# A change to a kernel

A Trainium2 kernel in Tile. Each change is traced through the code before it is run; then its result is given, and at the end why.

## The inputs

From the reference program:

~~~python
D_MODEL = 2048
BATCH = 1
SEQ = 256
DEPTH = 1
PLE_DIM = 256
MIX_WIDTH = D_MODEL
N_HEADS = 8
QK_NOPE_DIM = 128
QK_ROPE_DIM = 64
V_HEAD_DIM = 128
QK_HEAD_DIM = QK_NOPE_DIM + QK_ROPE_DIM
Q_LORA = 512
KV_LORA = 256
ATTN_WIDTH = N_HEADS * V_HEAD_DIM
ROPE_THETA = 10000.0
Q_BLOCK = 128
SSM_WIDTH = MIX_WIDTH - ATTN_WIDTH
SSM_GROUP = 16
SSM_GROUPS = SSM_WIDTH // SSM_GROUP
SSM_STATE = 64
DT_MIN = 1e-3
DT_MAX = 1e-1
N_IN = Q_LORA + KV_LORA + QK_ROPE_DIM + SSM_WIDTH
D_FF = int(math.ceil((8 * D_MODEL / 3) / 256) * 256)
EPS = 1e-6
kernel_name = "hybrid_mla_s5_parallel_heads"
_first_inputs = setup_inputs
_narrow_inputs = setup_inputs
~~~

The reference program's inputs, by name, type and shape:

~~~text
x: float32 [1, 256, 2048]
p: float32 [1, 1, 256, 256]
positions: int32 [1, 256]
g_mix_norm: float32 [1, 2048]
w_in: float32 [1, 2048, 1856]
g_q_lora: float32 [1, 512]
w_uq: float32 [1, 512, 1536]
g_kv_lora: float32 [1, 256]
w_ukv: float32 [1, 256, 2048]
g_q_head: float32 [1, 192]
g_k_head: float32 [1, 192]
lam_re: float32 [1, 64, 64]
lam_im: float32 [1, 64, 64]
log_dt: float32 [1, 64]
b_re: float32 [1, 64, 64, 16]
b_im: float32 [1, 64, 64, 16]
c_re: float32 [1, 64, 16, 64]
c_im: float32 [1, 64, 16, 64]
d_skip: float32 [1, 64, 16]
w_glu: float32 [1, 1024, 1024]
b_glu: float32 [1, 1024]
g_out_attn: float32 [1, 1024]
g_out_ssm: float32 [1, 1024]
w_o: float32 [1, 2048, 2048]
g_ffn_norm: float32 [1, 2048]
w_gate: float32 [1, 2048, 5632]
w_up: float32 [1, 2048, 5632]
w_down: float32 [1, 5632, 2048]
g_ple_norm: float32 [1, 2048]
w_ple_gate: float32 [1, 2048, 2048]
w_ple_proj: float32 [1, 256, 2048]
~~~

## The kernel

This version passes the check below. Parts that the changes do not touch are left out, as marked.

~~~python
import math
from collections import deque
from contextlib import ExitStack
import numpy as np
import concourse.bass as bass
import concourse.tile as tile
from concourse import mybir
from concourse._compat import with_exitstack
F32 = mybir.dt.float32
F32R = mybir.dt.float32r
I32 = mybir.dt.int32
AF = mybir.ActivationFunctionType
ALU = mybir.AluOpType
AX = mybir.AxisListType
D = 2048
TOK = 256
NH = 8
DFF = 5632
EPS = 1e-6
TWO_PI = 2.0 * math.pi
INV_2PI = 1.0 / TWO_PI
MAGIC = 12582912.0
# ... lines 23 to 27 left out
PI_F = 3.1415925
SIN_SCALE = 6.283185
G_MIX, G_QL, G_KVL, G_OA, G_OS, G_FFN, G_PLE, B_GLU, G_QN, G_KN = 0, 16, 20, 22, 30, 38, 54, 70, 78, 79
N_G = 80
C_MASK, C_MEXP, C_A8 = 0, 128, 384
N_C = 392
class Slots:
    def __init__(self, pool, tags):
        self.pool, self.free, self.own = pool, deque(tags), {}
    def try_get(self, shape, name, dtype=F32):
        if not self.free:
            return None
        tag = self.free.popleft()
        t = self.pool.tile(shape, dtype, tag=tag, name=name)
        self.own[id(t)] = (tag, t)
        return t
    def held(self):
        return [x[1].tensor.name for x in self.own.values()]
    def get(self, shape, name, dtype=F32):
        n = 0
        while True:
            t = self.try_get(shape, name, dtype)
            if t is not None:
                return t
            n += 1
            if n > 2000:
                raise RuntimeError(f"no slot for {name}: {self.held()}")
            yield None
    def get_n(self, n, shape, name, dtype=F32):
        k = 0
        while len(self.free) < n:
            k += 1
            if k > 2000:
                raise RuntimeError(f"no {n} slots for {name}: {self.held()}")
            yield None
        return [self.try_get(shape, name, dtype) for _ in range(n)]
    def put(self, *ts):
        for t in ts:
            tag, _ = self.own.pop(id(t))
            self.free.append(tag)
W_AHEAD = 70
AHEAD = {'s5_params': -50, 'x_stats': 50, 'glu_out': -25, 'gate_task': -25, 'norm_task': -100, 'latent_norms': -50, 'z_task': -200, 'head_norms': -200}
class Sched:
    SLACK = 6
    def __init__(self, tc):
        self.tc, self.tasks, self.flags = tc, [], set()
        self.pe = self.dve = self.act = 0.0
    def advance(self, gen):
        a = AHEAD.get(gen.__name__, 0)
        if not a:
            return next(gen)
        with self.tc.high_priority(a):
            return next(gen)
    def add(self, gen, prio=1):
        if prio == 0:
            try:
                while self.advance(gen) is not None:
                    pass
            except StopIteration:
                return
        self.tasks.append([prio, gen])
        self.tasks.sort(key=lambda x: x[0])
    def room(self):
        return self.dve < self.pe + self.SLACK and self.act < self.pe + self.SLACK
    def step(self):
        self.dve = max(self.dve, self.pe - 3.0)
        self.act = max(self.act, self.pe - 3.0)
        for item in list(self.tasks):
            while item[0] == 0 or self.room():
                try:
                    v = self.advance(item[1])
                except StopIteration:
                    self.tasks.remove(item)
                    break
                if v is None:
                    break
    def until(self, flag):
        n = 0
        while flag not in self.flags:
            self.step()
            self.pe += 1.0
            n += 1
            if n > 2000:
                raise RuntimeError(f"{flag} never comes")
class Weights:
    RAW, PART = 5, 3
    def __init__(self, tc, pool, sched):
        self.tc, nc = tc, tc.nc
        self.nc, self.pool, self.sched, self.chunks = nc, pool, sched, []
        self.raw, self.part, self.n_dma, self.n_split = {}, {}, 0, 0
        self.extra, self.native = {}, set()
        self.mixed, self.kept, self.sums = set(), {}, None
    def block(self, w, k0, nk, c0, n):
        ids = []
        for k in range(k0, k0 + nk, 2):
            ids.append(len(self.chunks))
            self.chunks.append((w, k, c0, n))
        return ids
    def later(self, item, n):
        self.extra.setdefault(n, []).append(item)
    def load_to(self, i):
        while self.n_dma <= min(i, len(self.chunks) - 1):
            w, k, c0, n = self.chunks[self.n_dma]
            t = self.pool.tile([128, 2, n], F32, tag="raw", bufs=self.RAW, name="w_raw")
            self.nc.sync.dma_start(
                out=t, in_=w[k * 128:(k + 2) * 128, c0:c0 + n].rearrange("(k p) n -> p k n", p=128)
            )
            self.raw[self.n_dma] = t
            self.n_dma += 1
            for out, in_ in self.extra.pop(self.n_dma, ()):
                self.nc.sync.dma_start(out=out, in_=in_)
    def split_to(self, i):
        while self.n_split <= min(i, len(self.chunks) - 1):
            self.load_to(self.n_split)
            n = self.chunks[self.n_split][3]
            raw = self.raw.pop(self.n_split)
            if self.n_split in self.mixed:
                self.part[self.n_split] = self.mix(self.kept.pop(self.n_split - 1), raw)
                self.n_split += 1
                continue
            if self.n_split + 1 in self.mixed:
                self.kept[self.n_split] = raw
            if self.n_split in self.native:
                self.part[self.n_split] = (raw, None, 0.0)
                self.n_split += 1
                continue
            hi = self.pool.tile([128, 2, n], F32R, tag="w_hi", bufs=self.PART, name="w_hi")
            lo = self.pool.tile([128, 2, n], F32R, tag="w_lo", bufs=self.PART, name="w_lo")
            with self.tc.high_priority(W_AHEAD):
                self.nc.scalar.activation(out=hi, in_=raw, func=AF.Copy)
                self.nc.vector.tensor_tensor(out=lo, in0=raw, in1=hi.bitcast(F32), op=ALU.subtract)
            s = self.sched
            s.act += 2 * n * 0.83e-3 + 0.19
            s.dve = max(s.dve + 2 * n * 1.05e-3 + 0.06, s.act)
            self.part[self.n_split] = (hi, lo, s.dve)
            self.n_split += 1
    def mix(self, g, u):
        V, A, s = self.nc.vector, self.nc.scalar, self.sched
        last, raws, parts = self.sums
        def add(o, a, b):
            V.tensor_tensor(out=o, in0=a, in1=b, op=ALU.add)
        def part(h, l, r):
            A.activation(out=h, in_=r, func=AF.Copy)
            V.tensor_tensor(out=l, in0=r, in1=h.bitcast(F32), op=ALU.subtract)
        with self.tc.high_priority(W_AHEAD):
            add(raws[0][:, 0], g[:, 0], u[:, 0])
            add(raws[0][:, 1], u[:, 0], u[:, 1])
            part(last[:, 0], last[:, 1], u[:, 1])
            add(raws[1][:, 0], raws[0][:, 0], u[:, 1])
            add(raws[1][:, 1], raws[1][:, 0], g[:, 1])
            for r, (h, l) in zip(raws, parts):
                part(h, l, r)
        s.act += 5 * 512 * 0.83e-3 + 3 * 0.19
        s.dve = max(s.dve + 9 * 512 * 1.05e-3 + 0.42, s.act)
        (h0, l0), (h1, l1) = parts
        return ((last[:, 0], last[:, 1]), (h0[:, 0], l0[:, 0]), (h0[:, 1], l0[:, 1]),
                (h1[:, 0], l1[:, 0]), (h1[:, 1], l1[:, 1])), None, s.dve
    def take(self, i):
        self.split_to(i + self.PART - 1)
        self.load_to(i + self.PART - 1 + self.RAW)
        hi, lo, t = self.part.pop(i)
        self.sched.pe = max(self.sched.pe, t)
        return hi, lo
@with_exitstack
def hybrid_layer_kernel(
    ctx: ExitStack,
    tc: tile.TileContext,
    x, xT, pT, pos, gains, grope, prm, bE, b2, c2, dd, cst, eye, ivf, sel,
    w_in, w_uq, w_ukv, w_glu, w_o, w_gate, w_up, w_down, w_ple_gate, w_ple_proj,
    out,
):
    nc = tc.nc
    V, A, T = nc.vector, nc.scalar, nc.tensor
    big = ctx.enter_context(tc.tile_pool(name="big", bufs=1))
    wts = ctx.enter_context(tc.tile_pool(name="wts", bufs=1))
    con = ctx.enter_context(tc.tile_pool(name="con", bufs=1))
    sml = ctx.enter_context(tc.tile_pool(name="sml", bufs=2))
    psa = ctx.enter_context(tc.tile_pool(name="psa", bufs=1, space=bass.MemoryType.PSUM))
    psb = ctx.enter_context(tc.tile_pool(name="psb", bufs=1, space=bass.MemoryType.PSUM))
    dram = ctx.enter_context(tc.tile_pool(name="scratch", bufs=1, space=bass.MemoryType.DRAM))
    S = Slots(big, [f"s{i}" for i in range(39)])
    PP = Slots(psb, [f"pp{i}" for i in range(4)])
    sched = Sched(tc)
    W = Weights(tc, wts, sched)
    blk = {}
    blk["zq"] = W.block(w_in, 0, 16, 0, 512)
    W.native.update(blk["zq"][:2])
    blk["zkv"] = W.block(w_in, 0, 16, 512, 320)
    blk["u"] = [W.block(w_in, 0, 16, 832 + 512 * b, 512) for b in range(2)]
    blk["uq"], blk["ukv"] = [], []
    for g in range(2):
        blk["uq"] += [W.block(w_uq, 0, 4, 384 * b, 384) for b in (2 * g, 2 * g + 1)]
        blk["ukv"] += [W.block(w_ukv, 0, 2, 512 * b, 512) for b in (2 * g, 2 * g + 1)]
    blk["woa"] = []
    for b in (0, 2):
        lo = [W.block(w_o, 0, 4, 512 * c, 512) for c in (b, b + 1)]
        hi = [W.block(w_o, 4, 4, 512 * c, 512) for c in (b, b + 1)]
        blk["woa"].append((lo, hi))
    blk["glu"] = [W.block(w_glu, 0, 8, 512 * b, 512) for b in range(2)]
    blk["wos"] = [W.block(w_o, 8, 8, 512 * b, 512) for b in range(4)]
    blk["gu"] = []
    MIXED = (2, 4, 6)
    for b in range(11):
        ids = []
        for j in range(8):
            ids.append((j, W.block(w_gate, 2 * j, 2, 512 * b, 512)[0], W.block(w_up, 2 * j, 2, 512 * b, 512)[0]))
            if j in (MIXED[1:] if b == 0 else MIXED):
                W.mixed.add(ids[-1][2])
        blk["gu"].append(ids)
    blk["down"] = [W.block(w_down, 0, 44, 512 * b, 512) for b in range(4)]
    blk["pp"] = [W.block(w_ple_proj, 0, 2, 512 * b, 512) for b in range(4)]
    blk["ple"] = [W.block(w_ple_gate, 0, 16, 512 * b, 512) for b in range(4)]
    def wait_get(shape, name, dtype=F32):
        n = 0
        while True:
            t = S.try_get(shape, name, dtype)
            if t is not None:
                return t
            sched.step()
            sched.pe += 1.0
            n += 1
            if n > 2000:
                raise RuntimeError(f"no slot for {name}: {S.held()}")
    def wait_n(n, shape, name, dtype=F32):
        return [wait_get(shape, name, dtype) for _ in range(n)]
    gc = con.tile([128, N_G], F32, name="gc")
    ident = con.tile([128, 128], F32, name="ident")
    id_r = con.tile([128, 128], F32R, name="id_r")
    mask_r = con.tile([128, 128], F32R, name="mask_r")
    ones = con.tile([128, 1], F32, name="ones")
    half_pi = con.tile([128, 1], F32, name="half_pi")
    gqk = con.tile([128, 1], F32, name="gqk")
    half = con.tile([128, 2], F32, name="half")
    b_half = con.tile([128, 8], F32, name="b_half")
    g_os = con.tile([128, 8], F32, name="g_os")
    def stat(name, *dims):
        return con.tile([128, *dims], F32, name=name)
    rx, rx2 = (stat(n, 2) for n in ("rx", "rx2"))
    pk, nat, nat2 = stat("pk", 2, 68), stat("nat", 2, 4), stat("nat2", 2, 4)
    r_a, r_s, r_f, r_p = (stat(n, 2) for n in ("r_a", "r_s", "r_f", "r_p"))
    ss_zk = stat("ss_zk", 2, 2)
    ss_z, ss_kv, ss_kr = ss_zk[:, 0], ss_zk[:, 1], stat("ss_kr", 2)
# ... lines 270 to 276 left out
    def size(ap):
        n = 1
        for d in ap.shape[1:]:
            n *= d
        return n
    def in_psum(*aps):
        return any(a.tensor.name.startswith(("acc", "pp_")) for a in aps)
    def tt(o, a, b, op=ALU.mult):
        V.tensor_tensor(out=o, in0=a, in1=b, op=op)
        sched.dve += size(o) * 1.05e-3 + 0.1
    def ts(o, a, s1, s2=None, op0=ALU.mult, op1=ALU.add):
        V.tensor_scalar(out=o, in0=a, scalar1=s1, scalar2=s2, op0=op0, **({} if s2 is None else {"op1": op1}))
        sched.dve += size(o) * 0.55e-3 + 0.1
    def stt(o, a, s, b, op0=ALU.mult, op1=ALU.add):
        V.scalar_tensor_tensor(out=o, in0=a, scalar=s, in1=b, op0=op0, op1=op1)
        sched.dve += size(o) * 1.05e-3 + 0.1
    def act(o, i, f, **k):
        A.activation(out=o, in_=i, func=f, **k)
        sched.act += size(o) * 0.83e-3 + 0.19 + 0.09 * sum(n in k for n in ("accum_out",))
    def mm(o, a, b, start, stop):
        T.matmul(out=o, lhsT=a, rhs=b, start=start, stop=stop)
    def small(n):
        sched.pe += n
    def rsqrt(o, v, n):
        h = sml.tile([128, n], I32, tag=f"rs_h{n}", name="rs_h")
        z = sml.tile([128, n], F32, tag=f"rs_z{n}", name="rs_z")
        V.tensor_scalar(out=h, in0=v.bitcast(I32), scalar1=1, scalar2=None, op0=ALU.logical_shift_right)
        V.tensor_scalar(out=o.bitcast(I32), in0=h, scalar1=-1.0, scalar2=float(0x5F3759DF), op0=ALU.mult, op1=ALU.add)
        sched.dve += 0.6
        for _ in range(3):
            tt(z, o, o)
            stt(z, z, -0.5, v, ALU.mult, ALU.mult)
            stt(o, z, 1.5, o, ALU.add, ALU.mult)
    def split(hi, lo, src, g=None):
        if g is None:
            act(hi, src, AF.Copy)
            tt(lo, src, hi.bitcast(F32), ALU.subtract)
        else:
            act(hi, src, AF.Copy, scale=g)
            stt(lo, src, g, hi.bitcast(F32), ALU.mult, ALU.subtract)
    def transpose(o, i, idt=None):
        T.transpose(out=o, in_=i, identity=ident if idt is None else idt)
        small(0.11)
    def chunk(cid, accs, lhs, first, last):
        w, k, c0, n = W.chunks[cid]
        wh, wl = W.take(cid)
        if wl is None:
            for kk in range(2):
                for t in range(2):
                    mm(accs[t][:, :n], st["lhs32"][:, k + kk, 128 * t:128 * t + 128], wh[:, kk], first and kk == 0,
                       last and kk == 1)
                sched.pe += 8 * (n * 0.417e-3 + 0.003)
                sched.step()
            return
        for kk, t in ((0, 0), (1, 0), (0, 1), (1, 1)) if last else ((0, 0), (0, 1), (1, 0), (1, 1)):
            ah, al = lhs(k + kk, t)
            mm(accs[t][:, :n], ah, wh[:, kk], first and kk == 0, False)
            mm(accs[t][:, :n], ah, wl[:, kk], False, False)
            mm(accs[t][:, :n], al, wh[:, kk], False, last and kk == 1)
            sched.pe += 3 * (n * 0.417e-3 + 0.003)
            if t == 1:
                sched.step()
    def accs2():
        return [psa.tile([128, 512], F32, tag="acc", bufs=4, name="acc") for _ in range(2)]
    def block(ids, lhs, need=None):
        accs = accs2()
        for i, cid in enumerate(ids):
            if need is not None:
                need(W.chunks[cid][1])
            chunk(cid, accs, lhs, i == 0, i == len(ids) - 1)
        return accs
    def pp_get(name):
        return PP.get([128, 512], "pp_" + name)
    def quarter(pt, i):
        return pt[:, i * 128:i * 128 + 128]
    def splits(*items):
        for hi, lo, src, g in items:
            if g is None:
                act(hi, src, AF.Copy)
            else:
                act(hi, src, AF.Copy, scale=g)
        yield None
        for hi, lo, src, g in items:
            if g is None:
                tt(lo, src, hi.bitcast(F32), ALU.subtract)
            else:
                stt(lo, src, g, hi.bitcast(F32), ALU.mult, ALU.subtract)
    st = {}
    KP = 10
    NWU = 30
    X0, B0, NE = 18, 8, 22
    GATE = "y0"
    def s5_params():
        pr = st["prm"]
        m = st["cs"][:, C_MEXP:C_MEXP + 256]
        a8c = st["cs"][:, C_A8:C_A8 + 8]
        ktab = dram.tile([2, 64, 4, 512], F32, name="ktab")
        ws = yield from S.get_n(4, [128, 4, 256], "wp")
        sub = [w[:, i] for w in ws for i in range(4)]
        lr, dt, xx, th, mg1, mgm, k1, r1, s1, c1, rm, sm, cm, prr, pri, tmp = sub
        NB = 160
        li = pr[:, 256:512]
        act(dt, pr[:, 512:768], AF.Exp)
        ts(lr, pr[:, 0:256], -1e-4, None, ALU.min)
        yield None
        tt(xx, lr, dt)
        tt(th, li, dt)
        tt(r1, xx, m)
        yield None
        act(mg1[:, :NB], xx[:, :NB], AF.Exp)
        act(mgm, r1, AF.Exp)
        ts(k1, th, INV_2PI, MAGIC, ALU.mult, ALU.add)
        ts(k1, k1, -MAGIC, None, ALU.add)
        stt(r1, k1, -P1, th)
        stt(r1, k1, -P2, r1)
        yield None
        stt(r1, k1, -P3, r1)
        stt(r1, k1, -P4, r1)
        tt(rm, r1, m)
        ts(r1, r1, PI_F, -PI_F, ALU.min, ALU.max)
        yield None
        ts(k1, rm, INV_2PI, MAGIC, ALU.mult, ALU.add)
        ts(k1, k1, -MAGIC, None, ALU.add)
        stt(rm, k1, -P1, rm)
        stt(rm, k1, -P2ALL, rm)
        ts(rm, rm, PI_F, -PI_F, ALU.min, ALU.max)
# ... lines 403 to 405 left out
        act(s1[:, :NB], r1[:, :NB], AF.Sin)
        act(c1[:, :NB], c1[:, :NB], AF.Sin, scale=-1.0, bias=half_pi)
        act(sm, rm, AF.Sin)
        act(cm, cm, AF.Sin, scale=-1.0, bias=half_pi)
        yield from rope_prep()
        yield None
# ... lines 412 to 429 left out
        tt(cre, cre, den)
        tt(cim, cim, t2, ALU.subtract)
        tt(prr, mgm, cm)
        tt(cim, cim, den)
        tt(pri, mgm, sm)
        yield None
        ddt = cm[:, 0:128].rearrange("p (i h) -> p i h", h=16)
        nc.gpsimd.dma_start(out=ddt, in_=dd)
        tab = s1.rearrange("p (r n) -> p r n", r=2)
        t3, t4 = c1[:, :128], c1[:, 128:256]
        tt(tab[:, 0], cre[:, :128], prr[:, :128])
        tt(t3, cim[:, :128], pri[:, :128])
        tt(tab[:, 1], cre[:, :128], pri[:, :128])
        tt(tab[:, 0], tab[:, 0], t3, ALU.subtract)
        tt(t4, cim[:, :128], prr[:, :128])
        tt(tab[:, 1], tab[:, 1], t4, ALU.add)
        dtab = dram.tile([2, 2, 128, 64], F32, name="dtab")
        nc.gpsimd.dma_start(out=dtab.rearrange("r q p n -> p r q n"), in_=tab.rearrange("p r (q n) -> p r q n", q=2))
        yield None
        keep = yield from S.get([128, 3, 256], "keep")
        ta, tb, mg4 = (keep[:, i] for i in range(3))
        f4, f8 = lr[:, :32], lr[:, 32:64]
        kk = mg1
        ts(f4, rm[:, 224:256], INV_2PI)
        ts(f8, f4, 8.0, MAGIC, ALU.mult, ALU.add)
        ts(f8, f8, -MAGIC, None, ALU.add)
        stt(f8, f4, 8.0, f8, ALU.mult, ALU.subtract)
        V.tensor_copy(mg4[:, 0:32], mgm[:, 224:256])
        for f, t in ((f8, ta), (f4, tb)):
            t_ = t.rearrange("p (g a) -> p g a", a=8)
            tt(t_, f[:, :, None].to_broadcast([128, 32, 8]), a8c[:, None, :].to_broadcast([128, 32, 8]))
            ts(kk, t, MAGIC, -MAGIC, ALU.add, ALU.add)
            tt(t, t, kk, ALU.subtract)
        st["keep"] = keep
        yield 1
        bc = st["c2"]
        et = yield from S.get([128, 1024], "et")
        while W.n_dma < B0 + 2:
            yield None
        bb = yield from S.get_n(2, [128, 32, 32], "bb")
        for b_ in bb:
            nc.gpsimd.memset(b_, 0.0)
        br2, bi2 = (st["b2"][:, i].rearrange("p (g h) -> p g h", h=16) for i in range(2))
        cb = [c[:, 128:160, None].to_broadcast([128, 32, 16]) for c in (cre, cim)]
# ... lines 474 to 477 left out
        for s in range(2):
            p = slice(64 * s, 64 * s + 64)
            tt(bb[0][p, :, 16 * s:16 * s + 16], e0[p], e1[p], ALU.subtract)
        yield 1
        tt(e0, bi2, cb[0])
        tt(e1, br2, cb[1])
        yield 1
        for s in range(2):
            p = slice(64 * s, 64 * s + 64)
            stt(bb[1][p, :, 16 * s:16 * s + 16], e0[p], -1.0, e1[p], ALU.mult, ALU.subtract)
        yield 1
        S.put(st["b2"], st["prm"], et, *ws[:3])
        st.update(bb=bb, dtab=dtab, ktab=ktab, ddt=ddt, ws3=ws[3],
                  pw=[q[:, 128:256].rearrange("p (l g) -> p g l", l=4)[:, :, :, None] for q in (prr, pri)],
                  cc=[bc[:, i].rearrange("p (g h) -> p g h", h=16) for i in range(2)])
        sched.flags.add("params")
    def cmul(o0, o1, e, a, b):
# ... lines 495 to 499 left out
        yield 1
        tt(o0, o0, e, ALU.subtract)
        yield 1
        tt(e, a[1], b[0])
# ... lines 504 to 506 left out
    def s5_tables(rho):
        while "params" not in sched.flags or rho and GATE not in sched.flags:
            yield None
        dtab, ktab, ddt, bb = (st[n] for n in ("dtab", "ktab", "ddt", "bb"))
        tre, tim, bre, bim = yield from S.get_n(4, [128, 1024], "e")
        n_e = max(W.n_dma + 1, NE)
        for i, t in enumerate((tre, tim)):
            src = bass.AP(tensor=dtab.tensor, offset=dtab.offset + (2 * i + rho) * 8192,
# ... lines 515 to 543 left out
        for l in range(3):
            z, kl = 16 * (3 - l), ks[l // 2][hp, l % 2]
            nc.gpsimd.memset(kl[:, :, 0:z], 0.0)
            nc.gpsimd.tensor_copy(kl[:, :, z:64], k3[:, :, 0:64 - z])
        for i in range(2):
            nc.gpsimd.dma_start(out=ktab[rho, :, 2 * i:2 * i + 2], in_=ks[i][hp].rearrange("p l i e -> p l (i e)"))
        S.put(*ks)
        yield 1
        ef = et.rearrange("p i e -> p (i e)")
        ere, eim = yield from S.get_n(2, [128, 1024], "e")
        while W.n_dma < n_e + 4:
            yield None
        yield from cmul(ere, eim, ef, (tre, tim), (bre, bim))
        S.put(tre, tim, bre, bim, et)
        mt = yield from S.get([128, 16, 64], "mt")
        for ih in range(2):
            for s in range(2):
                src = bass.AP(tensor=ktab.tensor, offset=ktab.offset + ((rho * 2 + ih) * 2 + s) * 16 * 2048,
                              ap=[[512, 4], [2048, 16], [1, 512]])
                nc.gpsimd.dma_start(out=mt[64 * s:64 * s + 64, 8 * ih:8 * ih + 8, :].rearrange("p i e -> p (i e)"),
                                    in_=src)
        if rho == 1:
# ... lines 566 to 569 left out
    def rot_tables(rho):
        while "params" not in sched.flags or rho and GATE not in sched.flags:
            yield None
        ta, tb, mg4 = (st["keep"][:, i] for i in range(3))
        ta, tb = (t.rearrange("p (g a) -> p g a", a=8) for t in (ta, tb))
        g = slice(16 * rho, 16 * rho + 16)
# ... lines 576 to 582 left out
        yield 1
        tt(sf, sf, cf, ALU.subtract)
        yield None
        act(cf, sf, AF.Abs)
        V.memset(d3[:, :, 0:1], 0.0)
        yield 1
        act(cf, cf, AF.Sin, scale=-SIN_SCALE, bias=half_pi)
        act(sf, sf, AF.Sin, scale=SIN_SCALE)
        yield 1
        if rho == 1:
            S.put(st["keep"])
        st["rot", rho] = cf, sf, dc
        sched.flags.add(f"rot{rho}")
    def u_task(s, acc):
# ... lines 597 to 599 left out
        for t in range(2):
            for j in range(2):
                p = slice(64 * j, 64 * j + 64)
                for ih in range(2):
                    act(ud[ih].rearrange("c i r (j h) -> c j r i h", j=4)[:, 3 - 2 * t - j],
                        acc[t][p].rearrange("c (r q i h) -> c q r i h", r=2, q=2, h=16)[:, ih],
                        AF.Copy, scale=rx[p, t:t + 1])
        yield None
        for ih in range(2):
# ... lines 609 to 616 left out
    def s5_half(rho):
        while not {f"um{rho}", f"tab{rho}", f"rot{rho}"} <= sched.flags:
            yield None
        um = st["um", rho]
# ... lines 621 to 720 left out
        act(co, co, AF.Sin, scale=-1.0, bias=half_pi)
# ... lines 722 to 726 left out
    def rope(o, v, base, nh):
        rt = st["rope"]
        tb = [rt["tab"][:, base + i, :, None, :].to_broadcast([128, 2, nh, 32]) for i in range(4)]
        a, b = (rt["tmp"][:, i * 64 * nh:(i + 1) * 64 * nh].rearrange("p (t h d) -> p t h d", t=2, h=nh)
                for i in range(2))
        v1, v2, o1, o2 = v[:, :, :, 0:32], v[:, :, :, 32:64], o[:, :, :, 0:32], o[:, :, :, 32:64]
        tt(o1, v1, tb[0])
        tt(a, v2, tb[1])
        tt(o2, v2, tb[2])
        tt(b, v1, tb[3])
        tt(o1, o1, a, ALU.subtract)
        tt(o2, o2, b, ALU.add)
    def factors():
        v = sml.tile([128, 2, 2], F32, tag="fv2", name="fv")
        r = sml.tile([128, 2, 2], F32, tag="fr", name="fr")
        for i, width in enumerate((512, 256)):
            stt(v[:, i], ss_zk[:, i], 1.0 / width, rx2, ALU.mult, ALU.mult)
        ts(v, v, EPS, None, ALU.add)
        rsqrt(r.rearrange("p i t -> p (i t)"), v.rearrange("p i t -> p (i t)"), 4)
        tt(pk[:, :, 64:66], r.rearrange("p i t -> p t i"), rx[:, :, None].to_broadcast([128, 2, 2]))
    def order(a):
        return a.rearrange("p (c t j) -> p t j c", t=2, j=2)
# ... lines 749 to 789 left out
    def head_norms(g):
        hs = slice(4 * g, 4 * g + 4)
        v = sml.tile([128, 2, 2, 4], F32, tag="vqk", name="vqk")
        rk = sml.tile([128, 2, 2, 4], F32, tag="rk", name="rk")
# ... lines 794 to 806 left out
    def pair_views(b):
        q = qs[b][:, 0:768].rearrange("p (t h d) -> p t h d", t=2, h=2)
        qr = qs[b][:, 768:1024].rearrange("p (t h d) -> p t h d", t=2, h=2)
        k = ks_[b][:, 0:512].rearrange("p (t h d) -> p t h d", t=2, h=2)
        kr = ks_[b][:, 512:768].rearrange("p (t h d) -> p t h d", t=2, h=2)
        return q, qr, k, kr
# ... lines 813 to 866 left out
    def head(b, d, qkT, rT, left):
# ... lines 868 to 887 left out
        mx = sml.tile([128, 2], F32, tag="mx", name="mx", bufs=4)
        nb = sml.tile([128, 2], F32, tag="nb", name="nb", bufs=4)
        sm = sml.tile([128, 2], F32, tag="sm", name="sm", bufs=4)
        rows = [slice(0, 128), slice(128, 384)]
# ... lines 892 to 942 left out
        if st["heads"] == NH:
            v = sml.tile([128, 2], F32, tag="fv", name="fv")
# ... lines 945 to 947 left out
    def row_sums(o, r):
        tmp, hi, lo = o
        a11, a21, a12, a22 = (r[:, 128 * i:128 * i + 128] for i in range(4))
        s = [tmp[:, 128 * i:128 * i + 128] for i in range(4)]
        tt(s[0], a22, a21, ALU.subtract)
        tt(s[2], a11, a21, ALU.subtract)
        tt(s[1], a11, s[0], ALU.add)
        tt(s[3], a12, s[1], ALU.subtract)
        act(hi, tmp, AF.Copy)
        tt(lo, tmp, hi.bitcast(F32), ALU.subtract)
    def norm_task(xt, cb, ss, hi, lo, g0, flag, mixed=None):
        for t in range(2):
            pt = yield from pp_get("n")
            act(pt, xt(t, cb), AF.Square, accum_out=ss[:, cb, t:t + 1])
            PP.put(pt)
        for i0 in range(0, 4, 2):
# ... lines 964 to 970 left out
            if mixed is not None and 2 * cb + i0 // 2 in mixed:
                k, o = 4 * cb + i0, mixed[2 * cb + i0 // 2]
                w = yield from S.get([128, 2, 512], "rows")
                for i in range(2):
                    act(w[:, 0, 256 * i:256 * i + 256], pt[:, i * 256:i * 256 + 256], AF.Copy,
                        scale=gc[:, g0 + k + i:g0 + k + i + 1])
                yield None
                row_sums((w[:, 1], o[:, 0], o[:, 1]), w[:, 0])
# ... lines 979 to 982 left out
    def total_rstd(r, ss):
        v = sml.tile([128, 2], F32, tag="sv", name="sv")
        u = sml.tile([128, 2], F32, tag="su", name="su")
        tt(v, ss[:, 0], ss[:, 1], ALU.add)
        tt(u, ss[:, 2], ss[:, 3], ALU.add)
        tt(v, v, u, ALU.add)
        ts(v, v, 1.0 / D, EPS, ALU.mult, ALU.add)
        rsqrt(r, v, 2)
    def tiles4(hi, lo, k0=0):
        def lhs(k, t):
            k -= k0
            s = slice(128 * t, 128 * t + 128)
            return hi[k // 4][:, k % 4, s], lo[k // 4][:, k % 4, s]
        return lhs
# ... lines 997 to 1002 left out
    wu = con.tile([128, 256], mybir.dt.bfloat16, name="wu")
# ... lines 1004 to 1024 left out
    st["prm"] = pr
    nc.gpsimd.dma_start(out=st["rope"]["pos"], in_=pos)
    nc.gpsimd.dma_start(out=st["rope"]["invf"], in_=ivf)
    nc.gpsimd.dma_start(out=st["rope"]["g"], in_=grope)
    nc.sync.dma_start(out=gc, in_=gains)
    for i in range(8):
        q, h = i // 2, i % 2
        nc.sync.dma_start(out=xr[q][:, 2 * h:2 * h + 2, :], in_=xT[:, 2 * i:2 * i + 2, :])
        W.load_to(min(i, 4))
    W.extra[6] = [(pr, prm.rearrange("p a b -> p (a b)")), (cs[:, 0:N_C], cst)]
    W.extra[7] = [(ident, eye), (cs[:, N_C:N_C + 512], sel)]
# ... lines 1036 to 1044 left out
    def h_half(q):
        for i in range(2):
            k = 2 * q + i
            a, b = k // 4, k % 4
            split(hh[a][:, b], hl[a][:, b], xr[a][:, b], gc[:, G_MIX + k:G_MIX + k + 1])
    hf = wait_get([128, 4, 256], "hf")
    st["lhs32"] = hf
    for k in range(4):
        act(hf[:, k], xr[0][:, k], AF.Copy, scale=gc[:, G_MIX + k:G_MIX + k + 1])
    def setup_task():
        act(id_r, ident, AF.Copy)
        act(mask_r, cs[:, C_MASK:C_MASK + 128], AF.Copy)
        tt(gqk, gc[:, G_QN:G_QN + 1], gc[:, G_KN:G_KN + 1])
        act(b_half, gc[:, B_GLU:B_GLU + 8], AF.Copy, scale=0.5)
        act(g_os, gc[:, G_OS:G_OS + 8], AF.Copy, scale=0.5)
        yield 1
    lhs_h = tiles4(hh, hl)
    h_next = [2]
    def need_h(k):
        while h_next[0] < 8 and k + 2 >= 2 * h_next[0]:
            h_half(h_next[0])
            h_next[0] += 1
        if h_next[0] == 8:
            S.put(*xr)
            h_next[0] = 9
        if k == KP:
            sched.add(s5_params(), 3)
    def x_stats():
        while W.n_dma < X0 + 5:
            yield None
        for i, xt in enumerate(xt_):
# ... lines 1076 to 1078 left out
        v = sml.tile([128, 2], F32, tag="fv", name="fv")
# ... lines 1080 to 1088 left out
    zk = wait_get([128, 2, 2, 256], "zk", F32R)
    acc = block(blk["zq"], lhs_h, need_h)
    sched.add(z_task("zq", 512, 4, zqh, zql, G_QL, acc, ss_z, False), 0)
    split(hh[0], hl[0], hf)
    S.put(hf)
    acc = block(blk["zkv"], lhs_h)
    sched.add(z_task("zkv", 320, 2, zk[:, 0], zk[:, 1], G_KVL, acc, ss_kv, True), 0)
    sched.until("rx")
    for rho in range(2):
        sched.add(rot_tables(rho), 3 + rho)
        sched.add(s5_tables(rho), 3 + rho)
        sched.add(s5_half(rho), 3 + rho)
    acc = block(blk["u"][0], lhs_h)
    sched.add(setup_task(), 2)
    sched.add(u_task(0, acc), 0)
    sched.add(latent_norms(), 0)
    acc = block(blk["u"][1], lhs_h)
    sched.add(u_task(1, acc), 0)
    S.put(*hh, *hl)
# ... lines 1108 to 1113 left out
    def qkv(g):
        for b in (2 * g, 2 * g + 1):
            qs.append(wait_get([128, 1024], "q_tok"))
            qkv_evac(b, block(blk["uq"][b], lhs_q), True)
        sched.until("fk")
        for b in (2 * g, 2 * g + 1):
            ks_.append(wait_get([128, 1024], "k_tok"))
            vs.append(wait_get([128, 2, 256], "v"))
            qkv_evac(b, block(blk["ukv"][b], lhs_kv), False)
        sched.add(head_norms(g), 0)
        for b in (2 * g, 2 * g + 1):
            sched.add(head_pair(b), 1)
    qkv(0)
    qkv(1)
    S.put(zqh, zql, zk)
    xs = [wait_n(2, [128, 1024], "xs") for _ in range(2)]
    for t in range(2):
        for h in range(2):
            nc.gpsimd.dma_start(out=xs[t][h], in_=x[128 * t:128 * t + 128, 1024 * h:1024 * h + 1024])
    def xv(t, cb):
        return xs[t][cb // 2][:, 512 * (cb % 2):512 * (cb % 2) + 512]
    def residual(acc, r, cb):
        for t in range(2):
            stt(xv(t, cb), acc[t], r[:, t:t + 1], xv(t, cb))
    oh, ol = st["o"]
    lhs_o = tiles4(oh, ol)
    for p, (lo, hi) in enumerate(blk["woa"]):
        acc = accs2(), accs2()
        for j, part in enumerate((lo, hi)):
            if p == 0:
                sched.until("hd3" if j == 0 else "hd7")
            for i in range(2):
                for n, cid in enumerate(part[i]):
                    chunk(cid, acc[i], lhs_o, j == 0 and n == 0, j == 1 and n == 1)
        sched.until("oa")
        for i in range(2):
# ... lines 1150 to 1157 left out
    def glu_out(b, acc):
        for c in range(4):
            act(sg[b][:, c], acc[c][:, 0:256], AF.Tanh, scale=0.5, bias=b_half[:, 4 * b + c:4 * b + c + 1])
        yield None
        for c in range(4):
# ... lines 1163 to 1171 left out
        if b == 1:
# ... lines 1173 to 1179 left out
            v = sml.tile([128, 2], F32, tag="fv", name="fv")
# ... lines 1181 to 1185 left out
    for b in range(2):
        acc = accs2() + accs2()
        ids = blk["glu"][b]
        for i, cid in enumerate(ids):
            w, k, c0, n = W.chunks[cid]
            if i == 2:
                sched.until("y1")
                if b == 0:
                    for l, t in zip((yf, yh, yl), st["y", 1]):
                        l.append(t)
            wh, wl = W.take(cid)
            for kk in range(2):
                yk = (k + kk) // 4, (k + kk) % 4
                ah, al = yh[yk[0]][:, yk[1]], yl[yk[0]][:, yk[1]]
                for c in range(4):
                    o = acc[c][:, 0:256]
                    cc = slice(128 * c, 128 * c + 128)
                    mm(o, wh[:, kk, cc], ah, i == 0 and kk == 0, False)
                    mm(o, wh[:, kk, cc], al, False, False)
                    mm(o, wl[:, kk, cc], ah, False, i == len(ids) - 1 and kk == 1)
                sched.pe += 1.3
                sched.step()
        sched.add(glu_out(b, acc), 0)
    S.put(*yh, *yl)
    fh = wait_n(4, [128, 4, 256], "fh", F32R)
    fl = wait_n(4, [128, 4, 256], "fl", F32R)
    rows = {j: wait_get([128, 2, 512], "sum", F32R) for j in MIXED}
    lhs_s = tiles4(sh, sl, 8)
    def need_s(k):
        sched.until(f"s{(k - 8) // 4}")
    for b in range(4):
        acc = block(blk["wos"][b], lhs_s, need_s)
        sched.until("os")
        residual(acc, r_s, b)
        sched.add(norm_task(xv, b, ss_f, fh, fl, G_FFN, "hf", rows), 0)
    S.put(*sh, *sl)
    lhs_f = tiles4(fh, fl)
    wsg = wait_n(2, [128, 2, 512], "wsg")
    uc = wait_get([128, 2, 512], "uc")
    W.sums = (wait_get([128, 2, 512], "w_last", F32R), wait_n(2, [128, 2, 512], "w_sum"),
              [wait_n(2, [128, 2, 512], "w_mix", F32R) for _ in range(2)])
    gr, gh, gl = [], [], []
    def gate_task(b):
        h = yield from S.get([128, 4, 256], "g")
        gr.append(h)
        f2 = lambda a: a.rearrange("p k n -> p (k n)")
        for i0 in range(0, 4, 2):
            pt = yield from pp_get("g")
            for i in range(2):
                for t in range(2):
                    transpose(quarter(pt, 2 * i + t), wsg[b % 2][:, t, (i0 + i) * 128:(i0 + i) * 128 + 128])
            yield None
            act(f2(h[:, i0:i0 + 2]), pt, AF.Copy)
            PP.put(pt)
        sched.flags.add(f"g{b}")
        yield 1
    def products(o, a, w, first, last):
        mm(o, a[0], w[0], first, False)
        mm(o, a[0], w[1], False, False)
        mm(o, a[1], w[0], False, last)
        sched.pe += 3 * 0.227
    def pair(j, cg, cu, acc, pq, lhs, rows, first, last):
        k = W.chunks[cg][1]
        wh, wl = W.take(cg)
        G = [(wh[:, i], wl[:, i]) for i in range(2)]
        if pq is None:
            for c, cid in enumerate((cg, cu)):
                if c:
                    wh, wl = W.take(cid)
                    G = [(wh[:, i], wl[:, i]) for i in range(2)]
                for kk, t in ((0, 0), (1, 0), (0, 1), (1, 1)) if last else ((0, 0), (0, 1), (1, 0), (1, 1)):
                    products(acc[2 * t + c], lhs(k + kk, t), G[kk], first and kk == 0, last and kk == 1)
                    if t == 1:
                        sched.step()
            return
        p1, p5, p6, p7, first, last = pq
        r = [(rows[j][:, 0, 128 * i:128 * i + 128], rows[j][:, 1, 128 * i:128 * i + 128]) for i in range(4)]
        products(p1, lhs(k, 0), G[0], first, last)
        products(acc[0], lhs(k + 1, 0), G[1], False, False)
        sched.step()
        (w22, t1, t3, t2, t4), _ = W.take(cu)
        products(acc[1], r[3], w22, False, False)
        sched.step()
        products(p5, r[0], t1, first, last)
        products(p7, r[2], t3, first, last)
        sched.step()
        products(p6, r[1], t2, first, last)
        products(acc[2], lhs(k + 1, 1), t4, False, False)
        sched.step()
    def shared(pq, a, b):
        p1, p5, p6, p7 = pq[:4]
        act(a[:, 0], p1, AF.Copy)
        act(b[:, 1], p5, AF.Copy)
        tt(b[:, 0], a[:, 0], p6, ALU.subtract)
        tt(a[:, 1], b[:, 0], p7, ALU.add)
        PP.put(*pq[:4])
        tt(b[:, 0], b[:, 0], b[:, 1], ALU.add)
        tt(b[:, 1], a[:, 1], b[:, 1], ALU.add)
    def wait_pp(name):
        n = 0
        while True:
            t = PP.try_get([128, 512], "pp_" + name)
            if t is not None:
                return t
            sched.step()
            sched.pe += 1.0
            n += 1
            if n > 2000:
                raise RuntimeError("no bank")
    def mixed_block(ids, lhs, rows, a, b, need):
        acc = accs2() + accs2()
        pq, left = None, sum(i[2] in W.mixed for i in ids)
        n = left
        for i, (j, cg, cu) in enumerate(ids):
            need(j)
            m = cu in W.mixed
            if m and pq is None:
                pq = [wait_pp("p") for _ in range(4)]
            pair(j, cg, cu, acc, pq + [left == n, left == 1] if m else None, lhs, rows, i == 0, i == len(ids) - 1)
            left -= m
            if m and left == 0:
                shared(pq, a, b)
        return acc
    def need_f(j):
        sched.until(f"hf{j // 2}" if j < MIXED[1] else "hf3")
    for b in range(11):
        ws = wsg[b % 2]
        acc = mixed_block(blk["gu"][b], lhs_f, rows, ws, uc, need_f)
        if b == 0:
            total_rstd(r_f, ss_f)
        for t in range(2):
            tt(ws[:, t], ws[:, t], acc[2 * t], ALU.add)
            act(ws[:, t], ws[:, t], AF.Silu, scale=r_f[:, t:t + 1])
            tt(uc[:, t], acc[2 * t + 1], uc[:, t], ALU.subtract)
            tt(ws[:, t], ws[:, t], uc[:, t])
        sched.add(gate_task(b), 0)
    S.put(*fh, *fl, *rows.values(), uc, W.sums[0], *W.sums[1], *W.sums[2][0], *W.sums[2][1])
    lhs_g = tiles4(gh, gl)
    def need_g(k):
        while len(gh) <= min(k // 4 + 1, 10):
            i = len(gh)
            sched.until(f"g{i}")
            gh.append(wait_get([128, 4, 256], "gh", F32R))
            gl.append(wait_get([128, 4, 256], "gl", F32R))
            split(gh[i], gl[i], gr[i])
            S.put(gr[i])
    ph, pl = [], []
    for b in range(4):
        ph.append(wait_get([128, 4, 256], "ph", F32R))
        pl.append(wait_get([128, 4, 256], "pl", F32R))
        acc = block(blk["down"][b], lhs_g, need_g)
        residual(acc, r_f, b)
        sched.add(norm_task(xv, b, ss_p, ph, pl, G_PLE, "hp"), 0)
        if b == 0:
            S.put(*wsg)
            pr32 = wait_get([128, 2, 256], "pr32")
            nc.gpsimd.dma_start(out=pr32, in_=pT)
            prh = wait_get([128, 2, 256], "prh", F32R)
            prl = wait_get([128, 2, 256], "prl", F32R)
            split(prh, prl, pr32)
            S.put(pr32)
    S.put(*gh, *gl)
    pj = wait_n(4, [128, 2, 512], "pj")
    for c in range(4):
        acc = block(blk["pp"][c], lambda k, t: (prh[:, k, 128 * t:128 * t + 128],
                                                prl[:, k, 128 * t:128 * t + 128]))
        for t in range(2):
            act(pj[c][:, t], acc[t], AF.Copy)
    S.put(prh, prl)
    lhs_h2 = tiles4(ph, pl)
    def need_p(k):
        sched.until(f"hp{(k + 1) // 4}")
    po = wait_n(2, [128, 2, 512], "po")
    for b in range(4):
        acc = block(blk["ple"][b], lhs_h2, need_p)
        if b == 0:
            total_rstd(r_p, ss_p)
        n = 256 if b == 3 else 512
        for t in range(2):
            for c in range(0, 512, n):
                o, cc = po[b % 2][:, t, c:c + n], slice(c, c + n)
                act(o, acc[t][:, cc], AF.Sigmoid, scale=r_p[:, t:t + 1])
                tt(o, o, pj[b][:, t, cc])
                tt(o, o, xv(t, b)[:, cc], ALU.add)
                nc.sync.dma_start(out=out[128 * t:128 * t + 128, 512 * b + c:512 * b + c + n], in_=o)
def _constants():
    c = np.zeros((128, N_C), np.float32)
    q = np.arange(128)
    c[:, C_MASK:C_MASK + 128] = np.where(q[None, :] <= q[:, None], 0.0, -1e30)
    c[:, C_MEXP:C_MEXP + 128] = ((q // 16) % 4 + 1)[:, None]
    c[:, C_MEXP + 128:C_MEXP + 256] = np.repeat(np.arange(1, 5), 32)[None, :]
    c[:, C_A8:C_A8 + 8] = np.arange(8)[None, :]
    return c
def _layout(inp):
# ... lines 1380 to 1385 left out
    a["pos"] = np.asarray(inp["positions"])[0].reshape(2, 128).T
    rows = [f(n).reshape(-1, 128) for n in ("g_mix_norm", "g_q_lora", "g_kv_lora", "g_out_attn", "g_out_ssm",
                                            "g_ffn_norm", "g_ple_norm", "b_glu")]
    gq, gk = f("g_q_head"), f("g_k_head")
    rows += [gq[None, :128], gk[None, :128]]
    a["gains"] = np.concatenate(rows, 0).T
    gr = np.stack([gq[128:160], gq[160:192], gk[128:160], gk[160:192]])
    a["grope"] = np.broadcast_to(gr[None], (128, 4, 32))
    prm = []
    for n in ("lam_re", "lam_im", "log_dt"):
# ... lines 1396 to 1400 left out
        s = v.transpose(1, 3, 0, 2).reshape(128, 1, 32)
        prm.append(np.concatenate([e, np.broadcast_to(s, (128, 4, 32)).reshape(128, 128)], 1))
    a["prm"] = np.stack(prm, 1)
    be, b2 = [], []
    for n in ("b_re", "b_im"):
        v = f(n).reshape(2, 2, 16, 64, 16)
        e = v.transpose(1, 4, 0, 2, 3)[:, None]
        be.append(np.broadcast_to(e, (2, 4, 16, 2, 16, 64)).reshape(128, 2048))
        b2.append(v.transpose(1, 3, 0, 2, 4).reshape(128, 512))
    a["bE"] = np.stack(be, 1)
    a["b2"] = np.stack(b2, 1)
# ... lines 1412 to 1428 left out
def kernel(**inputs):
# ... lines 1430 to 1433 left out
    for name, v in _layout(inputs).items():
        v = np.ascontiguousarray(v)
        arrays[f"in_{name}_dram"] = v
        args.append(nc.dram_tensor(f"in_{name}_dram", v.shape, mybir.dt.from_np(v.dtype), kind="ExternalInput").ap())
    args.append(nc.dram_tensor("out_0_dram", (TOK, D), F32, kind="ExternalOutput").ap())
    with tile.TileContext(nc) as tc:
        hybrid_layer_kernel(tc, *args)
    r = _run(nc, [arrays], core_ids=[0])
    return r.results[0]["out_0_dram"].reshape(1, TOK, D)
~~~

## The check

Each version is built for the chip and then run in the instruction-level simulator with its race detector on. The run must end, and the outputs must be finite and agree with the reference within bounds. A version can fail by a data race, a semaphore race, a deadlock, NaN or inf, wrong values, a read of memory that it has not written, or a refusal by the build. The simulator fills memory that was never written with NaN and refuses most reads of bytes that still belong to an earlier tile. Tile gives a tile its slot at its first write; tiles of one tag take their slots in the order in which the code first writes them, while other ready work may be reordered; a deadlock over slots is found when the kernel is built.

## Change 1, to the kernel above

~~~diff
--- before.py
+++ after.py
@@ -66,6 +66,7 @@
             tag, _ = self.own.pop(id(t))
             self.free.append(tag)
 W_AHEAD = 70
+G_AHEAD = 100
 AHEAD = {'s5_params': -50, 'x_stats': 50, 'glu_out': -25, 'gate_task': -25, 'norm_task': -100, 'latent_norms': -50, 'z_task': -200, 'head_norms': -200}
 class Sched:
     SLACK = 6
@@ -116,7 +117,7 @@
         self.nc, self.pool, self.sched, self.chunks = nc, pool, sched, []
         self.raw, self.part, self.n_dma, self.n_split = {}, {}, 0, 0
         self.extra, self.native = {}, set()
-        self.mixed, self.kept, self.sums = set(), {}, None
+        self.mixed, self.kept, self.sums, self.more = set(), {}, None, deque()
     def block(self, w, k0, nk, c0, n):
         ids = []
         for k in range(k0, k0 + nk, 2):
@@ -128,7 +129,11 @@
     def load_to(self, i):
         while self.n_dma <= min(i, len(self.chunks) - 1):
             w, k, c0, n = self.chunks[self.n_dma]
-            t = self.pool.tile([128, 2, n], F32, tag="raw", bufs=self.RAW, name="w_raw")
+            if self.more and self.n_dma % 3 == 0:
+                self.more.rotate(1)
+                t = self.more[0]
+            else:
+                t = self.pool.tile([128, 2, n], F32, tag="raw", bufs=self.RAW, name="w_raw")
             self.nc.sync.dma_start(
                 out=t, in_=w[k * 128:(k + 2) * 128, c0:c0 + n].rearrange("(k p) n -> p k n", p=128)
             )
@@ -184,7 +189,7 @@
                 (h1[:, 0], l1[:, 0]), (h1[:, 1], l1[:, 1])), None, s.dve
     def take(self, i):
         self.split_to(i + self.PART - 1)
-        self.load_to(i + self.PART - 1 + self.RAW)
+        self.load_to(i + self.PART - 1 + self.RAW + len(self.more))
         hi, lo, t = self.part.pop(i)
         self.sched.pe = max(self.sched.pe, t)
         return hi, lo
@@ -1224,6 +1229,7 @@
     uc = wait_get([128, 2, 512], "uc")
     W.sums = (wait_get([128, 2, 512], "w_last", F32R), wait_n(2, [128, 2, 512], "w_sum"),
               [wait_n(2, [128, 2, 512], "w_mix", F32R) for _ in range(2)])
+    W.more.extend(wait_n(2, [128, 2, 512], "w_more"))
     gr, gh, gl = [], [], []
     def gate_task(b):
         h = yield from S.get([128, 4, 256], "g")
@@ -1313,13 +1319,18 @@
         acc = mixed_block(blk["gu"][b], lhs_f, rows, ws, uc, need_f)
         if b == 0:
             total_rstd(r_f, ss_f)
-        for t in range(2):
-            tt(ws[:, t], ws[:, t], acc[2 * t], ALU.add)
-            act(ws[:, t], ws[:, t], AF.Silu, scale=r_f[:, t:t + 1])
-            tt(uc[:, t], acc[2 * t + 1], uc[:, t], ALU.subtract)
-            tt(ws[:, t], ws[:, t], uc[:, t])
+        with tc.high_priority(G_AHEAD):
+            for t in range(2):
+                tt(ws[:, t], ws[:, t], acc[2 * t], ALU.add)
+                act(ws[:, t], ws[:, t], AF.Silu, scale=r_f[:, t:t + 1])
+            for t in range(2):
+                tt(uc[:, t], acc[2 * t + 1], uc[:, t], ALU.subtract)
+            for t in range(2):
+                tt(ws[:, t], ws[:, t], uc[:, t])
         sched.add(gate_task(b), 0)
-    S.put(*fh, *fl, *rows.values(), uc, W.sums[0], *W.sums[1], *W.sums[2][0], *W.sums[2][1])
+    more = list(W.more)
+    W.more.clear()
+    S.put(*more, *fh, *fl, *rows.values(), uc, W.sums[0], *W.sums[1], *W.sums[2][0], *W.sums[2][1])
     lhs_g = tiles4(gh, gl)
     def need_g(k):
         while len(gh) <= min(k // 4 + 1, 10):
~~~

### Trace

1. Hunks in order.
 - `G_AHEAD = 100`: a priority constant.
 - `self.more = deque()`: a list of extra weight buffers.
 - `load_to`: while `more` is non-empty, each chunk with `n_dma % 3 == 0` is loaded into `more[0]` after `rotate(1)`; the others keep tag `raw` (5 slots).
 - `take`: load lookahead grows by `len(self.more)`.
 - `W.more.extend(wait_n(2, ...))`: two tags of pool `big`, 4 KiB per partition each.
 - SwiGLU tail: same six vector ops and two activations, reordered, at high priority.
 - End of gate/up: `W.more.clear()`, then `S.put(*more, *fh, ...)`.

2. Operands and space. A chunk here is [128, 2, 512] F32, the shape of `w_more`, in SBUF; DMA, ScalarE and VectorE may all use it. No new tag appears, and these tags already hold tiles of 4 KiB per partition, so no bytes are added to pool `big`. Do the tags suffice? Printed holders during gate/up: `xs` 4, `fh`+`fl` 8, `rows` 3, `wsg` 2, `uc` 1, `w_last` 1, `w_sum` 2, `w_mix` 4, `w_more` 2, which is 27. `gate_task` adds 11 `g` tiles by b = 10, giving 38 of 39. It fits if the left-out lines have returned everything else.

3. Tail reorder. `ws[:, t]` gets add, Silu, then multiply; `uc[:, t]` gets its subtract before that multiply. The second loop touches only `uc[:, t]` and acc[1], acc[3], so each dataflow edge is kept. Tile orders the tail's conflicting accesses by its own semaphores, and `with tc.high_priority` changes only choice among ready work. The tail closes.

4. Chunk numbers. zq 8, zkv 8, u 16 make 32; uq 8 gives 40, ukv 4 gives 44, woa 16 gives 60, glu 8 gives 68, wos 16 gives 84. gate/up is 84..259 and down starts at 260. The last wos `take(83)` has `more` empty: it splits to 85 and loads to 90, so `n_dma` = 91.

5. First trips with `more` = [m0, m1]. `take(84)` splits to 86 and loads 91, 92, 93; 93 is a multiple of 3, rotation gives m1. `take(87)` splits to 89 and loads 96 into m0. `take(90)` splits to 92 and loads 99 into m1. Has chunk 93 been read by then? `while self.n_split <= min(i, ...)` with i = 92 stops at `n_split` = 93, so it has not. `take(91)` then pops `raw[93]`, which is m1, now written by chunk 99.

6. Consequence. Both DMAs write the same tile object, so Tile orders DMA 93, DMA 99, then the reader, in code order. No race arises; the reader simply gets chunk 99. Chunk 93 is `w_up` at j = 4, b = 0 and is in `W.mixed`, so `mix` forms its sums from `w_up` rows of j = 7. The pattern repeats at every i divisible by 3: seven unsplit chunks i+3..i+9 hold three multiples of 3 for two buffers. Values would be finite and wrong, if the kernel runs.

7. Tag `raw` itself. Among seven chunks in flight four or five use it, plus a kept gate chunk. A sixth tile's DMA waits for `mix`, whose up chunk was loaded earlier on the queue, so this closes. It also shows that a `raw` tile is released only after a reader that the code writes later than the next tile of its tag.

8. The last trips. Index 93/3 = 31 went to m1, so odd multiples use m1: 261 (87) m1, 264 (88) m0, 267 (89) m1. `take(258)` loads 267; `take(259)` splits to 261 and loads 268. So when `more` is cleared, 264 sits unread in m0 and 267 in m1. `self.raw` still names those tiles, yet `S.put(*more, ...)` hands their tags out first. Who takes them, and when is the old data read?

9. Readers: `take(260)` splits 262, `take(261)` 263, `take(262)` splits 264 and so reads m0, `take(265)` splits 267 and reads m1. Takers: by step 2 one free tag stands ahead of the returned ones. `ph[0]` takes it, `pl[0]` takes the first of `more`, and `need_g(0)` gives `gh[0]` the second. `list(W.more)` after the rotate for 267 has m1 in front, so `pl[0]` succeeds m1 and `gh[0]` succeeds m0.

10. Is `pl[0]` harmful? It is written by `norm_task` after the whole first down block, by which time 267 is split. It closes.

11. Is `gh[0]` harmful? Its first write is `split(gh[i], gl[i], gr[i])` in `need_g(0)`. The tag has bufs=1, so that write needs m0 released, and the release depends on all accessors, the split of 264 among them. That split writes a `w_hi` tile from three slots: 264 takes the slot after 261 (261, 262, 263 occupy them). The slot of 261 is freed by the matmuls of 261, down rows k = 2, 3, whose lhs is `hi[0][:, 2..3]`, that is `gh[0]`. The chain closes on itself: `gh[0]` write → release of m0 → split of 264 → `w_hi` of 261 → matmul of 261 → `gh[0]`. Reordering cannot break it, since tiles of one tag are first written in code order.

12. How firm is the tag count? With one, two or three free tags ahead, `gh[0]` or another early operand of `lhs_g` still succeeds an unread buffer. With none, `ph[0]` and `pl[0]` take both and the cycle disappears, leaving step 6. Whether left-out lines hold one further tag cannot be seen.

13. Forecast. Two faults stand. The overwritten chunks of step 6 give wrong numbers on every schedule but need a run to show. The slot cycle of step 11 is met earlier, while the kernel is built, if the printed tag count is complete. The build is expected to report a deadlock over slots; failing that, the outputs would be finite and wrong.

Verdict before the run: it deadlocks (chance of passing: 2 in 100).

### Result

The version deadlocked.

~~~text
DeadlockException: Deadlock detected!
Tile gh_7108 (needed by I-7110, InstActivation from kernel.py::299) is waiting for a slot of tag 's38' of pool 'big' (bufs=1); all of that tag's slots are held by w_more_3474.
Tile w_hi_7139 (needed by I-7141, InstActivation from kernel.py::162) is waiting for a slot of tag 'w_hi' (without tag= or offset=, a tile's tag is its name) of pool 'wts' (bufs=3); all of that tag's slots are held by w_hi_7055, w_hi_7072, w_hi_7116.
Tile w_raw_7181 (needed by I-7182, InstDMACopy from kernel.py::137) is waiting for a slot of tag 'raw' of pool 'wts' (bufs=5); all of that tag's slots are held by w_raw_6979, w_raw_7020, w_raw_7032, w_raw_7076, w_raw_7163.
Tile gh_7475 (needed by I-7477, InstActivation from kernel.py::299) is waiting for a slot of tag 's26' of pool 'big' (bufs=1); all of that tag's slots are held by g_3831.
If the tiles on a line above must be live at the same time, raise bufs= for their tag or give some of them another tag.
  line 1450, in kernel: with tile.TileContext(nc) as tc:
~~~

## Trying a fix

Steps 8 to 11 found it: `gh_7108` is `gh[0]`, waiting on `s38` behind `w_more_3474`; `w_hi_7139` is likely chunk 263 waiting on 260. Chunks from 260 must avoid `more`. Step 6's overwrite also needs a period of 4: chunks i+2..i+9, kept gate included, then need two buffers.

~~~diff
--- before.py
+++ after.py
@@ -130,5 +130,5 @@
         while self.n_dma <= min(i, len(self.chunks) - 1):
             w, k, c0, n = self.chunks[self.n_dma]
-            if self.more and self.n_dma % 3 == 0:
+            if self.more and self.n_dma < self.stop and self.n_dma % 4 == 0:
                 self.more.rotate(1)
                 t = self.more[0]
@@ -1230,4 +1230,5 @@
     W.sums = (wait_get([128, 2, 512], "w_last", F32R), wait_n(2, [128, 2, 512], "w_sum"),
               [wait_n(2, [128, 2, 512], "w_mix", F32R) for _ in range(2)])
+    W.stop = blk["down"][0][0]
     W.more.extend(wait_n(2, [128, 2, 512], "w_more"))
     gr, gh, gl = [], [], []
~~~

The last chunks in `more` are 252 and 256, both split before the clear, so `gh[0]` waits on nothing that needs it. A buffer is reused after eight chunks, when `take(i)` has split or mixed chunk i+1. Near the end seven unsplit chunks share five `raw` slots; their DMAs wait for splits that need only earlier matmuls, so this should close. The tag count is unchanged. A fault in left-out lines remains a small risk. Chance of passing: 90 in 100.

The patched version passed the check.

The run confirms that the slot cycle is gone, in the check and not on a chip. The patch cures the fault and, by the code, step 6's overwrite; neither edit was run alone. It gives up every third chunk for every fourth, and `more` for down chunks. "Chunks from 260 must avoid `more`" is too strong: returning the two tags after those chunks are split would also break this cycle.

## Why change 1 failed

A tag may go back to the shared list while a reader is still to come, but not if that reader or its own slots depend on the tag's next tile. The rule comes from the first-write order of one tag, the code and the message. Before the change, weight chunks loaded ahead stayed in tag `raw` of pool `wts`, and none of them held a tag that `S` could hand to `gh[0]`.

On a chip. The build stops while the instructions are being ordered, so no program exists and nothing reaches a chip.

The trace in hindsight. The forecast was right. Step 11 decided it, on the count in steps 8 and 9. Its "261, 262, 263 occupy them" is not the state in which the build stopped: the message shows three `w_hi` tiles held and a fourth waiting, likely 260, 261 and 262 with 263 stopped, so the cycle closes one chunk sooner, through `gh[0][:, 0..1]`.

The doubt in step 12 is settled as far as the tag goes: a `gh` tile did succeed a `w_more` tile. Step 2's 38 of 39 rested on left-out lines and fits.

Step 6's overwrite never ran, since the build stopped first, but it holds in the code. The patched version lacks it: eight consecutive chunks hold exactly two multiples of 4, and the chunk eight back has been split or mixed before its buffer is loaded again.

To carry over. When a prefetch buffer's tag is returned to a shared list, list the chunks loaded into it but not yet read at that line. If the tag's next tile is an operand that the pending readers' slots depend on, the build meets a cycle.
